# A change to a kernel

A Trainium2 kernel in raw Bass. Each change is traced through the code before it is run; then its result is given, and at the end why.

## The inputs

From the reference program:

~~~python
D_MODEL = 1024
BATCH = 1
SEQ = 256
DEPTH = 2
N_MEM = 256
EPS = 1e-6
CONV_W = 512
CONV_K = 31
POOL_W = 512
POOL_GROUPS = 4
POOL_GW = POOL_W // POOL_GROUPS
POOL_WINDOWS = (2, 4, 8, 16)
MLSTM_W = 1024
MLSTM_HEADS = 4
MLSTM_DH = MLSTM_W // MLSTM_HEADS
MLSTM_CONV_K = 4
MLSTM_CHUNK = 64
N_BRANCH = 3
IN_COLS = 2 * CONV_W + POOL_W + 4 * MLSTM_W + 2 * MLSTM_HEADS + N_BRANCH * D_MODEL
XA_HEADS = 4
XA_DH = D_MODEL // XA_HEADS
D_FF = 2816
N_EXPERTS = 8
TOP_K = 2
D_FF_EXPERT = 3584
MOE_BLOCK = 128
N_DENSE = (DEPTH + 1) // 2
N_MOE = DEPTH // 2
kernel_name = "hybrid_conv_pool_mlstm_xattn_moe"
~~~

The reference program's inputs, by name, type and shape:

~~~text
x: float32 [1, 256, 1024]
mem: float32 [1, 256, 1024]
mem_norm_g: float32 [1024]
norm_mix_g: float32 [2, 1024]
w_in: float32 [2, 1024, 8712]
b_in: float32 [2, 8712]
conv_dw_w: float32 [2, 31, 512]
conv_dw_b: float32 [2, 512]
conv_ln_g: float32 [2, 512]
conv_ln_b: float32 [2, 512]
w_conv_out: float32 [2, 512, 1024]
pool_w: float32 [2, 4, 128, 128]
pool_scale: float32 [2, 512]
w_pool_out: float32 [2, 512, 1024]
mlstm_conv_w: float32 [2, 4, 2048]
mlstm_conv_b: float32 [2, 2048]
mlstm_norm_g: float32 [2, 1024]
w_mlstm_out: float32 [2, 1024, 1024]
w_out: float32 [2, 1024, 1024]
norm_xattn_g: float32 [2, 1024]
xa_wq: float32 [2, 1024, 1024]
xa_wk: float32 [2, 1024, 1024]
xa_wv: float32 [2, 1024, 1024]
xa_wo: float32 [2, 1024, 1024]
norm_ffn_g: float32 [2, 1024]
ffn_w1: float32 [1, 1024, 2816]
ffn_w3: float32 [1, 1024, 2816]
ffn_w2: float32 [1, 2816, 1024]
router_w: float32 [1, 1024, 8]
moe_w1: float32 [1, 8, 1024, 3584]
moe_w3: float32 [1, 8, 1024, 3584]
moe_w2: float32 [1, 8, 3584, 1024]
final_norm_g: float32 [1024]
~~~

## The kernel

This version passes the check below. Parts that the changes do not touch are left out, as marked.

~~~python
from contextlib import ExitStack
import concourse.bass as bass
from concourse import mybir
F32 = mybir.dt.float32
F32R = mybir.dt.float32r
I32 = mybir.dt.int32
ALU = mybir.AluOpType
ACT = mybir.ActivationFunctionType
AX = mybir.AxisListType.X
P = 128
T = 256
TT = T // P
D = 1024
KB = D // P
# ... lines 15 to 17 left out
CB = CONV_W // P
# ... lines 19 to 21 left out
HEADS = 4
DH = D // HEADS
D_FF = 2816
NE = 8
# ... lines 26 to 43 left out
N_FFG = D_FF // T
# ... lines 45 to 52 left out
NGE = D_FFE // FG
N_EXP = 6 * NGE
ERAW = 6
SLOTS = 128
# ... lines 57 to 59 left out
def expert_chunks():
    seq = []
    for g in range(NGE):
        seq += [("w1", g, 0), ("w1", g, 1), ("w3", g, 0), ("w3", g, 1)]
        if g:
# ... lines 65 to 73 stand in the diff
        steps.append((("chunk", c), 2 if kind in ("pw", "wp", "wc") else 1))
    plan, last, n = {}, [None] * 4, 0
# ... lines 76 to 106 left out
HALF = T
class Signal:
    def __init__(self, ctx, nc, name, mixer, ffn=0, before=0):
        self.sem = ctx.enter_context(nc.semaphore(name))
        self.before, self.mixer, self.layer = before, mixer, mixer + ffn
    def at(self, layer, n):
        return layer * self.layer + (self.before + n)
    @property
    def moe(self):
        return self.before + self.layer + self.mixer
class Chain:
    def __init__(self, eng, sem, per_layer):
        self.eng, self.sem, self.per_layer, self.base, self.n = eng, sem, per_layer, 0, 0
# ... lines 120 to 125 left out
    def link(self, ins):
        self.need(self.did(ins))
def trunk(nc, w, out):
    ctx = ExitStack()
    with ctx:
        def sb(name, shape, dt=F32):
            return ctx.enter_context(nc.sbuf_tensor(name, shape, dt))
        def sem(name):
            return ctx.enter_context(nc.semaphore(name))
# ... lines 135 to 145 left out
        q_t, k_t = sb("q_t", [P, KB, T]), sb("k_t", [P, KB, T])
# ... lines 147 to 152 left out
        vb_pool = sb("vb_pool", [P, D])
# ... lines 154 to 159 left out
        ident, ones = sb("ident", [P, P]), sb("ones", [P, P])
# ... lines 161 to 181 left out
        R_MW, R_MG, R_MEMG = 0, 64, 72
        PAR_ROWS = (124, 124, 80)
        def flat2(t):
            return t[:, :, :].rearrange("p a b -> p (a b)")
        e_raw = [*raw, flat2(mem_t), area, flat2(xf)]
# ... lines 187 to 193 stand in the diff
        sel = vflat[:, 0:T].rearrange("p (t s) -> p t s", t=TT)
        x_hi, x_lo = (flat2(t)[:, 0:D].rearrange("p (k s) -> p k s", k=KB) for t in (a_hi, a_lo))
        hid_e = [tuple(flat2(t)[:, D + i * FG:D + (i + 1) * FG].rearrange("p (k s) -> p k s", k=4) for t in (a_hi, a_lo)) for i in range(2)]
# ... lines 197 to 200 left out
        x_tok, mem_tok, xn_tok = (t[:, :, :].rearrange("p (t k) n -> p t (k n)", t=TT) for t in (q_t, k_t, xf))
        junk = (flat2(cacc), flat2(c31))
        g_rows, g_first = wdk[0:KB, 0, 0:P], rstd[:, 0, 0:KB]
        x_stat, m_stat = ([small[:, f + 2 * i:f + 2 * i + 2] for i in range(3)] for f in (48, 54))
        f_stat = [small[:, f:f + n] for f, n in ((52, 4), (56, 2), (58, 2), (60, 2))]
        f_junk = [vflat[:, T + i * 512:T + (i + 1) * 512] for i in range(3)] + [flat2(z_sig)[:, D:D + 512]]
        f_tile = (flat2(cacc), flat2(c31))
        r_stat = [small[:, 48 + 2 * i:50 + 2 * i] for i in range(2)]
# ... lines 209 to 221 left out
        best, second, pick1, pick2, gap, gap_e, g1, g2 = (table(TT) for _ in range(8))
        iota8p, total, over, incl, excl, zero8 = (table(NE) for _ in range(6))
        prods = [table((1 + 3 * TT) * NE).rearrange("p (a b) -> p a b", a=1 + 3 * TT) for _ in range(N_OVER)]
# ... lines 225 to 230 stand in the diff
        wif_in = sig("wif_landed", 16 * 2)
        vb_in = sig("v_bias_landed", 16)
# ... lines 233 to 236 left out
        lo_done = sig("lo_done", N_MIX, N_FF, before=RAW)
        pe_chunk = sig("chunk_multiplied", N_MIX, N_FF, before=SPL)
        const_done = sem("constants_done")
# ... lines 240 to 246 stand in the diff
        sq_add = sig("squares_added", 2)
# ... lines 248 to 302 left out
        y_hi = sig("merged_hi", 4)
        y_lo = sig("merged_lo", 4)
# ... lines 305 to 330 left out
        def esig(name, per_block, before=0):
            e = Signal(ctx, nc, name, per_block, 0, before)
            return e
        e_landed = [sem(f"e_landed{i}") for i in range(ERAW)]
        e_hi, e_lo = esig("e_hi", N_EXP), esig("e_lo", N_EXP, ERAW)
# ... lines 336 to 357 stand in the diff
        def at_layer(a, layer):
            return a[bass.ds(layer, 1)]
# ... lines 360 to 386 left out
        def _(sp):
# ... lines 388 to 390 left out
            def params(layer):
# ... lines 392 to 409 left out
                for lane, c0 in ((0, C_I), (32, C_F)):
                    src = at_layer(w["b_in"], layer)[:, c0:c0 + HEADS].rearrange("o h -> h o")
                    sp.dma_start(if_bias[lane:lane + HEADS, :], src).then_inc(ifb_in.sem, 16)
                    src = at_layer(w["w_in"], layer)[:, :, c0:c0 + HEADS].rearrange("o (k p) n -> p (o k) n", p=P)
                    sp.dma_start(wif[:, :, lane:lane + HEADS], src).then_inc(wif_in.sem, 16)
            def load(layer, c, src):
                sp.wait_ge(hi_done.sem, hi_done.at(layer, c + 1 - RAW))
                sp.wait_ge(lo_done.sem, lo_done.at(layer, c + 1 - RAW))
                sp.dma_start(shaped(raw[c % RAW], src), src).then_inc(landed[c % RAW], 16)
# ... lines 419 to 422 left out
            sp.dma_start(mem_tok, w["mem"][0].rearrange("(t p) d -> p t d", p=P)).then_inc(mem_in, 16)
            for layer in range(DEPTH):
                for c in range(0 if layer else RAW, N_MIX):
                    load(layer, c, chunk_source(layer, c))
# ... lines 427 to 433 stand in the diff
                    sp.wait_ge(wif_split.sem, wif_split.at(layer, 2))
# ... lines 435 to 446 left out
            def expert_load(b, m, e):
# ... lines 448 to 456 left out
                src = expert_source(e, m)
# ... lines 458 to 468 left out
            def store(b):
                for n in range(2):
                    c = slice(n * 512, (n + 1) * 512)
                    sp.wait_ge(f_out.sem, f_out.at(b, n + 1))
                    sp.dma_start(out[0, 0:P, c], f_tile[0][:, c]).then_inc(out_sem, 16)
                    sp.wait_ge(f_act.sem, f_act.at(b, F_STD + n + 1))
                    sp.dma_start(out[0, P:2 * P, c], f_tile[1][:, c]).then_inc(out_sem, 16)
            with sp.Fori(0, NE - 1) as b:
# ... lines 477 to 482 stand in the diff
                with sp.If(b < more):
                    e = sp.value_load(ids[0:1, bass.ds(b, 1)], min_val=0, max_val=NE - 1)
                    for m in range(N_EXP):
                        expert_load(b, m, e)
                    store(b)
                    sp.wait_ge(out_sem, 64 * b - 64 * (NE - 2))
                    sp.sem_inc(free, 1)
            sp.wait_ge(out_sem, 64)
        @block.gpsimd
        def _(pool):
# ... lines 493 to 495 left out
            for g, win in enumerate(POOL_WINDOWS):
                last = ch.did(pool.memset(rcnt[:, g, :], 1.0 / win))
            ch.need(last)
            for g, win in enumerate(POOL_WINDOWS):
                for t in range(win - 1):
                    last = ch.did(pool.memset(rcnt[:, g, t:t + 1], 1.0 / (t + 1)))
            ch.need(last)
            pool.affine_select(out=ident[:, :], in_=ident[:, :], compare_op=ALU.not_equal, fill=1.0, base=0,
                               pattern=[[-1, P]], channel_multiplier=1).then_inc(const_done, 1)
            pool.affine_select(out=selh[:, :, :], in_=selh[:, :, :], compare_op=ALU.not_equal, fill=1.0, base=0,
                               pattern=[[-1, HEADS], [0, P]], channel_multiplier=1).then_inc(const_done, 1)
# ... lines 507 to 514 left out
            def mixer(layer):
                for hd in range(HEADS):
                    pool.wait_ge(dec_exp.sem, dec_exp.at(layer, hd + 1))
                    d = dec[:, hd % 2, :].rearrange("p (b t) -> p b t", b=3)[:, 0:3:2, :]
                    pool.affine_select(out=d, in_=d, compare_op=ALU.is_ge, fill=0.0, base=0,
                                       pattern=[[0, 2], [1, P]], channel_multiplier=-1).then_inc(dec_done.sem, 1)
# ... lines 521 to 528 left out
            pool.affine_select(out=before, in_=before, compare_op=ALU.is_gt, fill=0.0, base=0,
                               pattern=[[1, P]], channel_multiplier=-1).then_inc(e_const, 1)
            pool.iota(iota_slot, pattern=[[1, P]], base=0, channel_multiplier=0, allow_small_or_imprecise_dtypes=True).then_inc(e_const, 1)
            pool.iota(iota8, pattern=[[1, NE]], base=0, channel_multiplier=0, allow_small_or_imprecise_dtypes=True).then_inc(e_const, 1)
# ... lines 533 to 538 stand in the diff
        def read_by(key, part):
# ... lines 540 to 553 left out
        def flat(a):
            return a.rearrange("p c t -> p (c t)")
# ... lines 556 to 561 left out
        def _(act):
# ... lines 563 to 573 left out
            def square(layer, n, j, src=h):
                if in_slots(layer, n):
                    dst = flat(xf[:, 2 * j:2 * j + 2, :])
                else:
                    act.wait_ge(summed.sem, summed.at(layer, 4 * n + j - 1))
                    dst = sq[:, j % 2, :]
# ... lines 580 to 758 left out
            def first_norm():
# ... lines 760 to 773 left out
                act.sem_inc(std_done.sem, 1)
                for c in range(1, SPL):
                    split(0, c)
            def mem_std():
                act.wait_ge(mem_in, 16)
                for t in range(TT):
                    act.activation(junk[t], mem_tok[:, t, :], ACT.Square, accum_out=m_stat[0][:, t:t + 1]).then_inc(x_ss, 1)
                act.wait_ge(x_ss, 2 * TT)
                act.activation(m_stat[1], m_stat[0], ACT.Sqrt, bias=eps[:, 0:1], scale=1.0 / D).then_inc(tok_std, 1)
# ... lines 783 to 789 stand in the diff
                    act.activation(flat(mem_t[:, 2 * i:2 * i + 2, :]), ps[4 + i][:, :], ACT.Copy).then_inc(tok_c, 1)
            def mixer(layer):
# ... lines 792 to 794 left out
                act.activation(wif_hi[:, :, :], wif[:, :, :], ACT.Copy).then_inc(wif_split.sem, 1)
# ... lines 796 to 848 left out
            act.sem_inc(hi_done.sem, RAW)
# ... lines 850 to 854 left out
            def gather_hi(b):
                for i in range(2):
                    act.wait_ge(gathered.sem, gathered.at(b, i + 1))
# ... lines 858 to 869 stand in the diff
                    if g >= 2:
                        act.wait_ge(e_turned.sem, e_turned.at(b, g - 1))
                    act.activation(act_e[g % 2], ps[(2 * g) % 4][:, :], ACT.Silu).then_inc(e_silu.sem, 1)
                turned = {E_AT["w1", n + 1, 1]: n for n in range(NGE - 1)} | {E_AT["w2", NGE - 2, 1]: NGE - 1}
                if m in turned:
# ... lines 875 to 884 stand in the diff
                    else:
                        gather_hi(b + 1)
            def e_block(b, last=False):
                for t in range(SPL, N_EXP + SPL):
                    if t < N_EXP:
                        e_split(b, t)
                    e_post(b, t - SPL, last)
                    if t >= N_EXP and not last:
                        e_split(b + 1, t - N_EXP)
            for i in range(4):
                act.wait_ge(tok_t, 4 + i + 1)
                if i == 0:
# ... lines 897 to 906 stand in the diff
                        i = 2 * n + tt
                        act.wait_ge(f_mul.sem, f_mul.at(b, i + 1))
                        act.activation(f_junk[i], ps[2 * tt + n][:, :], ACT.Square, accum_out=f_stat[0][:, i:i + 1]).then_inc(f_act.sem, 1)
                act.wait_ge(f_dve.sem, f_dve.at(b, F_SUM))
                act.activation(f_stat[2], f_stat[1], ACT.Sqrt, bias=eps[:, 0:1], scale=1.0 / D).then_inc(f_act.sem, 1)
                act.wait_ge(f_dve.sem, f_dve.at(b, F_RSTD))
                for n in range(2):
                    c = slice(n * 512, (n + 1) * 512)
                    act.activation(f_tile[1][:, c], f_tile[1][:, c], ACT.Copy, scale=f_stat[3][:, 1:2]).then_inc(f_act.sem, 1)
# ... lines 916 to 929 left out
        def _(dve):
# ... lines 931 to 1347 left out
            def select(b):
# ... lines 1349 to 1351 left out
                ins.then_inc(sel_done.sem, 1)
            def gates_of(b):
                for tt in range(TT):
                    ins = dve.tensor_copy(gate_src[:, tt:tt + 1], x_gate[tt][:, bass.ds(b, 1)])
                ins.then_inc(gate_ready.sem, 1)
            def gather_lo(b):
                for i in range(2):
# ... lines 1359 to 1375 stand in the diff
                dve.wait_ge(e_pe.sem, e_pe.at(b, m + 1))
                if kind == "w3" and i == 1:
                    dve.wait_ge(e_silu.sem, e_silu.at(b, g + 1))
                    dve.tensor_tensor(act_e[g % 2], act_e[g % 2], ps[(2 * g + 1) % 4][:, :], ALU.mult).then_inc(e_gated.sem, 1)
                turned = {E_AT["w1", n + 1, 1]: n for n in range(NGE - 1)} | {E_AT["w2", NGE - 2, 1]: NGE - 1}
                if m in turned:
                    n = turned[m]
# ... lines 1383 to 1396 stand in the diff
                        e_split(b, t)
                    e_post(b, t - SPL, last)
                    if t >= N_EXP and not last:
                        e_split(b + 1, t - N_EXP)
            def route():
                def both(step):
# ... lines 1403 to 1409 stand in the diff
                    src = raw_logit if top is best else logit
                    both(lambda tt, c: dve.tensor_reduce(top[:, c], src[tt], AX, ALU.max))
                    both(lambda tt, c: dve.tensor_scalar(cand[tt], src[tt], top[:, c], None, ALU.is_equal))
                    both(lambda tt, c: dve.scalar_tensor_tensor(cand[tt], cand[tt], -float(NE), iota8p, ALU.mult, ALU.add))
# ... lines 1414 to 1420 stand in the diff
                    ins = dve.tensor_tensor(r_mask[tt], oh1[tt], oh2[tt], ALU.add)
# ... lines 1422 to 1433 stand in the diff
                both(lambda tt, c: dve.tensor_scalar(r_gate[tt], oh1[tt], g1[:, c], None, ALU.mult))
                both(lambda tt, c: dve.scalar_tensor_tensor(r_gate[tt], oh2[tt], g2[:, c], r_gate[tt], ALU.mult, ALU.add))
                ch.link(dve.tensor_copy(by_block[:, 5:7, 0:NE], by_expert[:, 5:7, :]))
# ... lines 1437 to 1443 stand in the diff
                for j in range(N_OVER):
                    ins = dve.scalar_tensor_tensor(over_oh[j], excl, float(j), over, ALU.is_equal, ALU.mult)
# ... lines 1446 to 1455 left out
                ch.link(dve.tensor_scalar(ids_f[:, NBLK + 1:NBLK + 2], incl[:, NE - 1:NE], float(NE), None, ALU.add))
                dve.tensor_copy(ids[0:1, :], ids_f[0:1, :]).then_inc(ids_done, 1)
# ... lines 1458 to 1463 stand in the diff
                    n, tt = i // 2, i % 2
                    c = slice(n * 512, (n + 1) * 512)
                    dve.wait_ge(f_act.sem, f_act.at(b, i + 1))
                    dve.tensor_tensor(f_tile[tt][:, c], ps[2 * tt + n][:, :], vb_pool[:, c], ALU.mult).then_inc(f_dve.sem, 1)
                for i in range(3):
                    gained(i)
                dve.wait_ge(f_act.sem, f_act.at(b, 4))
                dve.tensor_tensor(f_stat[1], f_stat[0][:, 0:TT], f_stat[0][:, TT:2 * TT], ALU.add).then_inc(f_dve.sem, 1)
                gained(3)
                dve.wait_ge(f_act.sem, f_act.at(b, F_STD))
                dve.reciprocal(f_stat[3], f_stat[2]).then_inc(f_dve.sem, 1)
                dve.wait_ge(f_dve.sem, f_dve.at(b, F_RSTD))
                for n in range(2):
                    c = slice(n * 512, (n + 1) * 512)
                    dve.tensor_scalar(f_tile[0][:, c], f_tile[0][:, c], f_stat[3][:, 0:1], None, ALU.mult).then_inc(f_out.sem, 1)
# ... lines 1479 to 1485 stand in the diff
            with dve.Fori(NE, NBLK) as b:
                with dve.If(b < more):
# ... lines 1488 to 1498 stand in the diff
            def three(dst, wh, wl, xh, xl, start, stop):
                pe.matmul(dst, wh, xh, start=start, stop=False, skip_group_check=True)
# ... lines 1501 to 1509 left out
            def project(layer, c, xh, xl, ready=None, blocks=KB, first=0):
# ... lines 1511 to 1514 left out
                for k in range(blocks):
                    if ready and k % 2 == 0:
                        pe.wait_ge(ready[0].sem, ready[0].at(layer, ready[1] + k // 2 + 1))
                    for i in range(outs):
                        dst = bank(("chunk", c), i // 2)[:, (i % 2) * HALF:(i % 2 + 1) * HALF]
# ... lines 1520 to 1711 left out
            def mixer(layer):
# ... lines 1713 to 1715 left out
                for c in range(N_MIX):
# ... lines 1717 to 1720 left out
                    if layer == 0 and c == 0:
# ... lines 1722 to 1728 stand in the diff
                        input_forget(layer)
# ... lines 1730 to 1755 left out
            def dense(layer):
                for j, (what, g, i) in enumerate(FF_SEQ):
# ... lines 1758 to 1773 left out
                    else:
# ... lines 1775 to 1777 left out
                        last = g == N_FFG - 1
# ... lines 1779 to 1808 left out
            def by_token(done):
                for i in range(4):
                    for k in range(4):
                        ins = pe.transpose(ps[i][:, k * P:(k + 1) * P], xf[:, 4 * (i % 2) + k, (i // 2) * P:(i // 2 + 1) * P], ident[:, :])
                    ins.then_inc(done, 1)
            by_token(tok_t)
            pe.wait_ge(mask_done, 1)
            pe.wait_ge(e_const, 6)
            for n, (lhs, tt, first, last) in enumerate(((before, 0, True, True), (ones[:, :], 0, True, False), (before, 1, False, True),
# ... lines 1818 to 1824 stand in the diff
                    for k in range(4):
# ... lines 1826 to 1829 left out
                    ins.then_inc(gathered.sem, 1)
            def turn(b, g):
                pe.wait_ge(e_gated.sem, e_gated.at(b, g + 1))
                if g:
                    pe.wait_ge(e_hid_lo.sem, e_hid_lo.at(b, g))
# ... lines 1835 to 1849 stand in the diff
                        c = slice(k * D + n * 512, k * D + (n + 1) * 512)
                        ins = three(ps[4 + n][:, :], xh[:, 2 * i + k, :], xl[:, 2 * i + k, :], wh[:, c], wl[:, c],
                                    g == 0 and i == 0 and k == 0, end and k == 1)
                        if end and (n, k) == (0, 1):
                            ins.then_inc(y_half.sem, 1)
# ... lines 1855 to 1863 stand in the diff
                        pe.wait_ge(x_lo_done.sem, x_lo_done.at(b, i + 1))
                    for k in range(4):
                        c = slice(k * FG, (k + 1) * FG)
# ... lines 1867 to 1879 stand in the diff
                        for tt in range(TT):
                            ins = pe.matmul(ps[7][:, T:T + 1], sel[:, tt, :], gate_src[:, tt:tt + 1], start=(tt == 0), stop=(tt == 1), skip_group_check=True)
                        ins.then_inc(g_turned.sem, 1)
                    if kind == "w1" and i == 1 and g:
                        turn(b, g - 1)
# ... lines 1885 to 1919 stand in the diff
                    c = slice(n * 512, (n + 1) * 512)
                    for tt in range(TT):
                        dst, s = ps[2 * tt + n][:, :], sel_t[:, tt * P:(tt + 1) * P]
                        pe.matmul(dst, s, y_hi_e[:, c], start=False, stop=False, skip_group_check=True)
                        pe.matmul(dst, s, y_lo_e[:, c], start=False, stop=True, skip_group_check=True).then_inc(f_mul.sem, 1)
# ... lines 1925 to 1928 left out
            pe.wait_ge(ids_done, 1)
            more = pe.value_load(ids[0:1, NBLK + 1:NBLK + 2], min_val=NE, max_val=NBLK)
            with pe.Fori(NE, NBLK) as b:
                with pe.If(b < more):
                    pe.wait_ge(f_out.sem, f_out.at(b, 0))
# ... lines 1934 to 1940 stand in the diff
        'pool_w', 'pool_scale', 'w_pool_out', 'mlstm_conv_w', 'mlstm_conv_b', 'mlstm_norm_g', 'w_mlstm_out', 'w_out',
# ... lines 1942 to 1957 left out
~~~

## The check

Each version is built for the chip and then run in the instruction-level simulator with its race detector on. The run must end, and the outputs must be finite and agree with the reference within bounds. A version can fail by a data race, a semaphore race, a deadlock, NaN or inf, wrong values, a read of memory that it has not written, or a refusal by the build. The simulator fills memory that was never written with NaN and refuses most reads of bytes that still belong to an earlier tile.

## Change 1, to the kernel above

~~~diff
--- before.py
+++ after.py
@@ -65,9 +65,10 @@
             seq += [("w2", g - 1, 0), ("w2", g - 1, 1)]
     return seq + [("w2", NGE - 1, 0), ("w2", NGE - 1, 1)]
 ESEQ = expert_chunks()
+SUMS_AT = 4 * ERAW
+ROWS_AT = ESEQ.index(("w1", 3, 0))
 assert len(ESEQ) == N_EXP and N_EXP % ERAW == 0 and N_EXP % SPL == 0
 E_AT = {key: m for m, key in enumerate(ESEQ)}
-SPREAD_BANKS = (4, 5, 2, 3)
 def bank_plan():
     steps = []
     for c, (kind, i) in enumerate(MIX):
@@ -187,7 +188,11 @@
         h_tok = q_t[:, :, :].rearrange("p (t k) n -> p t (k n)", t=TT)
         y_hi_e, y_lo_e = (flat2(t)[:, 0:D] for t in (b_hi, b_lo))
         sel_t = flat2(b_hi)[:, D:D + T]
-        gate_src, gate_col = flat2(k_t)[:, 0:TT], flat2(k_t)[:, 8:9]
+        x_rows, y_rows = flat2(h)[:, 0:D], flat2(h)[:, D:2 * D]
+        slot_src = flat2(k_t)[:, 16:16 + 3 * TT].rearrange("p (t c) -> p t c", t=TT)
+        gate_src, gate_col, slot_vals = slot_src[:, :, 0], flat2(k_t)[:, 8:9], flat2(k_t)[:, 40:43]
+        gate_next = slot_vals[:, 0:1]
+        spare_row, spare_neg, row_sum = (flat2(k_t)[:, f:f + 1] for f in (24, 32, 48))
         before = flat2(k_t)[:, D:D + P]
         iota_slot = flat2(k_t)[:, D + P:D + 2 * P]
         vflat = vx[:, :, :, :].rearrange("p a b c -> p (a b c)")
@@ -225,6 +230,9 @@
         over_oh = [table(NE) for _ in range(N_OVER)]
         warm = table(1)
         ids = sb("ids", [1, 16], I32)
+        take_row, add_row = sb("take_row", [P, 1], I32), sb("add_row", [P, 1], I32)
+        h_rows = nc.dram_tensor("h_rows", (T, D), F32).ap()
+        h_sums = nc.dram_tensor("h_sums", (T + SLOTS, D), F32).ap()
         ps = [ctx.enter_context(nc.psum_tensor(f"ps{i}", [P, 512], F32)) for i in range(8)]
         landed = [sem(f"raw_landed{i}") for i in range(RAW)]
         par_in = sig("params_landed", 16 * 14)
@@ -240,7 +248,6 @@
         g_t, g_c = sem("first_gain_turned"), sem("first_gain_copied")
         x_ss, tok_std, x_scaled, pair_t = sem("x_squared"), sem("token_std"), sem("x_scaled"), sem("pairs_turned")
         tok_t = sem("stream_turned")
-        m_scaled = sem("mem_scaled")
         par_t = sig("params_transposed", 1)
         par_c = sig("params_copied", 1)
         squared = sig("squared", 12)
@@ -336,22 +343,26 @@
         e_pe = esig("e_multiplied", N_EXP, SPL)
         free = sem("e_chunk_free")
         e_const = sem("e_constants")
-        logits_mul, tok_c = sem("logits"), sem("tokens_copied")
-        r_gap, r_exp, mask_done, rank_mul, ids_done = sem("gate_gap"), sem("gate_exp"), sem("mask_done"), sem("rank_sums"), sem("ids_done")
+        logits_mul, tok_c = sem("logits_and_ranks"), sem("tokens_copied")
+        mask_done, ids_done = sem("mask_and_gap_done"), sem("ids_done")
         sel_done, gate_ready = esig("selected", 1), esig("slot_gates_ready", 1)
         y_half = esig("y_half_summed", 1)
         gathered, x_hi_done, x_lo_done = esig("gathered", 2), esig("x_hi", 2), esig("x_lo", 2)
         e_silu, e_gated, e_turned = esig("e_silu", NGE), esig("e_gated", NGE), esig("e_turned", NGE)
         e_hid_hi, e_hid_lo = esig("e_hidden_hi", NGE), esig("e_hidden_lo", NGE)
-        g_turned, g_copied = esig("g_turned", 1), esig("g_copied", 1)
-        y_hi_done, y_lo_done = esig("y_hi", 2), esig("y_lo", 2, 2)
-        spread = esig("spread", 4)
-        h_added = esig("h_added", 4)
-        def fsig(name, per_tail):
-            return Signal(ctx, nc, name, per_tail, 0, -(NE - 1) * per_tail)
-        f_mul, f_act, f_dve, f_out = (fsig(n, c) for n, c in (("f_multiplied", 4), ("f_scalar_steps", 7), ("f_vector_steps", 6), ("f_normalised", 2)))
-        F_STD, F_SUM, F_RSTD = 5, 4, 6
-        fg_in = sem("final_gain_landed")
+        def fsig(name, per_tail, before=0):
+            return Signal(ctx, nc, name, per_tail, 0, before - (NE - 1) * per_tail)
+        g_turned, g_copied = fsig("g_turned", 1), fsig("g_copied", 1)
+        ye_done, y_lo_done = esig("ye_done", 2, 2), fsig("y_lo", 2)
+        rows_mul, rows_read = esig("slot_rows_summed", 1, 1), esig("slot_rows_read", 1, 1)
+        x_rows_in, y_added = esig("x_rows_landed", 16), esig("y_rows_added", 16)
+        rows_out, added = sem("rows_stored"), esig("y_rows_in_sums", 1, 1)
+        f_mul, f_act, f_dve, f_out = (fsig(n, c) for n, c in (("f_multiplied", 4), ("f_scalar_steps", 7), ("f_vector_steps", 10), ("f_normalised", 2)))
+        F_STD, F_REFILL, F_SUM, F_RSTD = 5, 4, 8, 10
+        RES_BANKS = (1, 2, 3, 4)
+        def sum_part(i):
+            return f_tile[i // 2][:, (i % 2) * 512:(i % 2 + 1) * 512]
+        tail_in = sem("final_gain_and_sums_landed")
         dve_chain, act_chain, pool_chain = sem("dve_chain"), sem("act_chain"), sem("pool_chain")
         out_sem = sem("out_stored")
         block = ctx.enter_context(nc.Block())
@@ -427,7 +438,7 @@
                     if layer and c == WO0:
                         sp.wait_ge(wif_split.sem, wif_split.moe)
                         sp.wait_ge(pw_lo.sem, pw_lo.at(layer, 1))
-                        sp.dma_start(vb_pool[:, :], w["final_norm_g"].rearrange("(o n) -> o n", o=1).broadcast_to([P, D])).then_inc(fg_in, 16)
+                        sp.dma_start(vb_pool[:, :], w["final_norm_g"].rearrange("(o n) -> o n", o=1).broadcast_to([P, D])).then_inc(tail_in, 16)
                         sp.dma_start(rw, w["router_w"][0].rearrange("(k p) e -> p k e", p=P)).then_inc(g_in, 16)
                 if layer == 0:
                     sp.wait_ge(par_t.sem, par_t.at(layer, 1))
@@ -477,6 +488,10 @@
                 expert_block(b, b)
             for m in range(SPL, N_EXP):
                 expert_load(NE - 1, m, NE - 1)
+                if m == SUMS_AT:
+                    sp.wait_ge(added.sem, added.at(NE - 1, 0))
+                    for tt in range(TT):
+                        sp.dma_start(f_tile[tt], h_sums[tt * P:(tt + 1) * P, :]).then_inc(tail_in, 16)
             store(NE - 1)
             more = sp.value_load(ids[0:1, NBLK + 1:NBLK + 2], min_val=NE, max_val=NBLK)
             with sp.Fori(NE, NBLK) as b:
@@ -533,6 +548,33 @@
             pool.iota(iota8p, pattern=[[1, NE]], base=NE, channel_multiplier=0, allow_small_or_imprecise_dtypes=True).then_inc(e_const, 1)
             pool.memset(zero8, 0.0).then_inc(e_const, 1)
             pool.memset(by_block, 0.0).then_inc(e_const, 1)
+            for tt in range(TT):
+                pool.iota(slot_src[:, tt, 1:2], pattern=[[1, 1]], base=tt * P, channel_multiplier=1, allow_small_or_imprecise_dtypes=True).then_inc(e_const, 1)
+                pool.memset(slot_src[:, tt, 2:3], 1.0).then_inc(e_const, 1)
+            pool.iota(spare_row, pattern=[[1, 1]], base=T, channel_multiplier=1, allow_small_or_imprecise_dtypes=True).then_inc(e_const, 1)
+            pool.iota(spare_neg, pattern=[[1, 1]], base=-T, channel_multiplier=-1, allow_small_or_imprecise_dtypes=True).then_inc(e_const, 1)
+            pool.sem_inc(added.sem, 1)
+            pool.wait_ge(tok_c, 8)
+            pool.dma_start(h_rows.rearrange("(t p) d -> p t d", p=P), h_tok).then_inc(rows_out, 16)
+            pool.wait_ge(tok_c, 10)
+            pool.wait_ge(g_c, 3)
+            for tt in range(TT):
+                pool.dma_start(h_sums[tt * P:(tt + 1) * P, :], f_tile[tt]).then_inc(rows_out, 16)
+            pool.dma_start(h_sums[T:T + SLOTS, :], f_tile[0]).then_inc(rows_out, 16)
+            pool.wait_ge(rows_out, 64)
+            with pool.Fori(0, NE - 1) as b:
+                pool.wait_ge(rows_read.sem, rows_read.at(b + 1, 0))
+                pool.sem_inc(free, 1)
+                pool.wait_ge(gathered.sem, gathered.at(b, 2))
+                pool.sem_inc(free, 1)
+                pool.indirect_dma_start(out=x_rows, out_offset=None, in_=h_rows, in_offset=bass.IndirectOffsetOnAxis(ap=take_row[:, 0:1], axis=0),
+                                        bounds_check=T - 1, oob_is_err=False).then_inc(x_rows_in.sem, 16)
+                pool.wait_ge(ye_done.sem, ye_done.at(b, 2))
+                pool.sem_inc(free, 1)
+                pool.indirect_dma_start(out=h_sums, out_offset=bass.IndirectOffsetOnAxis(ap=add_row[:, 0:1], axis=0), in_=y_rows, in_offset=None,
+                                        bounds_check=T + SLOTS - 1, compute_op=ALU.add).then_inc(y_added.sem, 16)
+                pool.wait_ge(y_added.sem, y_added.at(b, 16))
+                pool.sem_inc(added.sem, 1)
         GATE_NO = {AT[kind, q]: 4 * n + q for n, kind in enumerate(("gb", "gc", "ga")) for q in range(4)}
         def bank(key, part=0):
             return ps[PLAN[key][part][0]]
@@ -783,7 +825,7 @@
             def mem_scale():
                 act.wait_ge(x_scaled, TT + 1)
                 for t in range(TT):
-                    act.activation(mem_tok[:, t, :], mem_tok[:, t, :], ACT.Copy, scale=m_stat[2][:, t:t + 1]).then_inc(m_scaled, 1)
+                    act.activation(mem_tok[:, t, :], mem_tok[:, t, :], ACT.Copy, scale=m_stat[2][:, t:t + 1]).then_inc(tok_std, 1)
             def mem_copy():
                 for i in range(4):
                     act.wait_ge(pair_t, KB // 2 + i + 1)
@@ -858,12 +900,16 @@
                     act.activation(x_hi[:, 4 * i:4 * i + 4, :].rearrange("p k s -> p (k s)"), ps[7 - i][:, :], ACT.Copy).then_inc(x_hi_done.sem, 1)
             def e_post(b, m, last=False):
                 kind, g, i = ESEQ[m]
+                if m == N_EXP - 1 and not last:
+                    act.wait_ge(y_half.sem, y_half.at(b, 1))
+                    act.activation(y_rows[:, 0:512], ps[4][:, :], ACT.Copy, scale=gate_col).then_inc(ye_done.sem, 1)
+                    return
                 if m == N_EXP - 1:
                     act.wait_ge(g_copied.sem, g_copied.at(b, 1))
                     act.wait_ge(y_half.sem, y_half.at(b, 1))
-                    act.activation(y_hi_e[:, 0:512], ps[4][:, :], ACT.Copy, scale=gate_col).then_inc(y_hi_done.sem, 1)
+                    act.activation(y_hi_e[:, 0:512], ps[4][:, :], ACT.Copy, scale=gate_col).then_inc(ye_done.sem, 1)
                     act.wait_ge(e_pe.sem, e_pe.at(b, m + 1))
-                    act.activation(y_hi_e[:, 512:D], ps[5][:, :], ACT.Copy, scale=gate_col).then_inc(y_hi_done.sem, 1)
+                    act.activation(y_hi_e[:, 512:D], ps[5][:, :], ACT.Copy, scale=gate_col).then_inc(ye_done.sem, 1)
                     return
                 act.wait_ge(e_pe.sem, e_pe.at(b, m + 1))
                 if kind == "w1" and i == 1:
@@ -875,10 +921,13 @@
                     n = turned[m]
                     act.wait_ge(e_turned.sem, e_turned.at(b, n + 1))
                     act.activation(hid_e[n % 2][0].rearrange("p k s -> p (k s)"), ps[6][:, :], ACT.Copy).then_inc(e_hid_hi.sem, 1)
-                if (kind, g, i) == ("w3", 0, 1):
+                if last and (kind, g, i) == ("w3", 0, 1):
                     act.wait_ge(g_turned.sem, g_turned.at(b, 1))
                     act.activation(gate_col, ps[7][:, T:T + 1], ACT.Copy)
                     act.activation(sel_t, ps[7][:, 0:T], ACT.Copy).then_inc(g_copied.sem, 1)
+                if (kind, g, i) == ("w3", 1, 1) and not last:
+                    act.wait_ge(rows_read.sem, rows_read.at(b, 0))
+                    act.activation(gate_col, gate_next, ACT.Copy)
                 if m == E_AT["w2", NGE - 2, 1]:
                     if last:
                         act.activation(warm, eps[:, 0:1], ACT.Sqrt)
@@ -897,10 +946,13 @@
                     act.wait_ge(x_scaled, TT + 2)
                 act.activation(h_tok[:, i // 2, (i % 2) * 512:(i % 2 + 1) * 512], ps[i][:, :], ACT.Copy,
                                scale=r_stat[1][:, i // 2:i // 2 + 1]).then_inc(tok_c, 1)
-            act.wait_ge(r_gap, 1)
-            act.activation(gap_e, gap, ACT.Exp).then_inc(r_exp, 1)
+            act.wait_ge(mask_done, 2)
+            act.activation(gap_e, gap, ACT.Exp).then_inc(tok_std, 1)
             e_split(0, SPL - 1)
             gather_hi(0)
+            for i in range(2):
+                act.wait_ge(tok_t, 8 + i + 1)
+                act.activation(sum_part(i), ps[RES_BANKS[i]][:, :], ACT.Copy).then_inc(tok_c, 1)
             def tail(b):
                 for n in range(2):
                     for tt in range(TT):
@@ -1359,17 +1411,26 @@
                     dve.wait_ge(x_hi_done.sem, x_hi_done.at(b, i + 1))
                     lo(x_lo[:, 4 * i:4 * i + 4, :].rearrange("p k s -> p (k s)"), ps[7 - i][:, :],
                        x_hi[:, 4 * i:4 * i + 4, :].rearrange("p k s -> p (k s)")).then_inc(x_lo_done.sem, 1)
-            def add_spread(b):
-                for n in range(4):
-                    dve.wait_ge(spread.sem, spread.at(b, n + 1))
-                    t = flat(h[:, 2 * n:2 * n + 2, :])
-                    dve.tensor_tensor(t, t, ps[SPREAD_BANKS[n]][:, :], ALU.add).then_inc(h_added.sem, 1)
+            def slot_rows(b, src):
+                dve.wait_ge(rows_mul.sem, rows_mul.at(b, 0))
+                ch.link(dve.tensor_copy(slot_vals, src))
+                ch.link(dve.scalar_tensor_tensor(row_sum, slot_vals[:, 2:3], spare_neg, slot_vals[:, 1:2], ALU.mult, ALU.add))
+                ch.link(dve.tensor_tensor(row_sum, row_sum, spare_row, ALU.add))
+                dve.tensor_copy(take_row[:, 0:1], row_sum).then_inc(rows_read.sem, 1)
+            def slot_gates(b):
+                dve.wait_ge(added.sem, added.at(b, 0))
+                dve.wait_ge(rows_read.sem, rows_read.at(b, 0))
+                ch.link(dve.tensor_copy(add_row[:, 0:1], take_row[:, 0:1]))
             def e_post(b, m, last=False):
                 kind, g, i = ESEQ[m]
+                if m == N_EXP - 1 and not last:
+                    dve.wait_ge(e_pe.sem, e_pe.at(b, m + 1))
+                    dve.tensor_scalar(y_rows[:, 512:D], ps[5][:, :], gate_col, None, ALU.mult).then_inc(ye_done.sem, 1)
+                    return
                 if m == N_EXP - 1:
                     dve.wait_ge(g_copied.sem, g_copied.at(b, 1))
                     for n in range(2):
-                        dve.wait_ge(y_hi_done.sem, y_hi_done.at(b, n + 1))
+                        dve.wait_ge(ye_done.sem, ye_done.at(b, n + 1))
                         c = slice(n * 512, (n + 1) * 512)
                         dve.scalar_tensor_tensor(y_lo_e[:, c], ps[4 + n][:, :], gate_col, as_f32(y_hi_e[:, c]), ALU.mult, ALU.subtract).then_inc(y_lo_done.sem, 1)
                     return
@@ -1383,14 +1444,14 @@
                     dve.wait_ge(e_hid_hi.sem, e_hid_hi.at(b, n + 1))
                     lo(hid_e[n % 2][1].rearrange("p k s -> p (k s)"), ps[6][:, :], hid_e[n % 2][0].rearrange("p k s -> p (k s)")).then_inc(e_hid_lo.sem, 1)
                 if (kind, g, i) == ("w3", 1, 1) and not last:
-                    dve.wait_ge(g_turned.sem, g_turned.at(b, 1))
+                    slot_gates(b)
                     dve.wait_ge(gathered.sem, gathered.at(b, 2))
                     select(b + 1)
                     gates_of(b + 1)
+                if m == ROWS_AT + 1 and not last:
+                    slot_rows(b + 1, ps[7][:, 0:3])
                 if m == E_AT["w2", NGE - 2, 1] and not last:
                     gather_lo(b + 1)
-                if (kind, g, i) == ("w1", 0, 1):
-                    add_spread(b)
             def e_block(b, last=False):
                 for t in range(SPL, N_EXP + SPL):
                     if t < N_EXP:
@@ -1403,7 +1464,7 @@
                     for tt in range(TT):
                         ins = step(tt, slice(tt, tt + 1))
                     ch.link(ins)
-                dve.wait_ge(e_const, 6)
+                dve.wait_ge(e_const, 12)
                 dve.wait_ge(logits_mul, 1)
                 raw_logit = [ps[5][:, tt * NE:(tt + 1) * NE] for tt in range(TT)]
                 for top, pick, one in ((best, pick1, oh1), (second, pick2, oh2)):
@@ -1414,7 +1475,7 @@
                     both(lambda tt, c: dve.tensor_reduce(pick[:, c], cand[tt], AX, ALU.min))
                     both(lambda tt, c: dve.tensor_scalar(one[tt], iota8, pick[:, c], None, ALU.is_equal))
                     if top is best:
-                        dve.wait_ge(tok_std, 3)
+                        dve.wait_ge(tok_std, 3 + TT)
                         dve.reciprocal(r_stat[1], r_stat[0]).then_inc(x_scaled, 1)
                         both(lambda tt, c: dve.scalar_tensor_tensor(logit[tt], one[tt], -3e38, raw_logit[tt], ALU.mult, ALU.add))
                 for tt in range(TT):
@@ -1422,12 +1483,12 @@
                 ins.then_inc(mask_done, 1)
                 ch.link(dve.tensor_tensor(gap, second, best, ALU.subtract))
                 dve.wait_ge(x_scaled, TT + 2)
-                dve.tensor_tensor(gap, gap, r_stat[1], ALU.mult).then_inc(r_gap, 1)
-                dve.wait_ge(rank_mul, 1)
+                dve.tensor_tensor(gap, gap, r_stat[1], ALU.mult).then_inc(mask_done, 1)
+                dve.wait_ge(logits_mul, 2)
                 both(lambda tt, c: dve.tensor_copy(r_rank[tt], ps[5][:, 16 + tt * NE:16 + (tt + 1) * NE]))
                 ch.link(dve.tensor_copy(by_block[:, 0:5, 0:NE], by_expert[:, 0:5, :]))
                 select(0)
-                dve.wait_ge(r_exp, 1)
+                dve.wait_ge(tok_std, 4 + TT)
                 ch.link(dve.tensor_scalar(g1, gap_e, 1.0, None, ALU.add))
                 ch.link(dve.reciprocal(g1, g1))
                 ch.link(dve.tensor_tensor(g2, gap_e, g1, ALU.mult))
@@ -1437,7 +1498,6 @@
                 gates_of(0)
             def further_blocks():
                 ch.link(dve.tensor_copy(total, ps[5][:, 32:32 + NE]))
-                dve.sem_inc(y_lo_done.sem, 2)
                 ch.link(dve.tensor_scalar(over, total, float(SLOTS), None, ALU.is_gt))
                 ch.link(dve.tensor_tensor_scan(incl, zero8, over, 0.0, ALU.add, ALU.add))
                 ch.link(dve.tensor_tensor(excl, incl, over, ALU.subtract))
@@ -1458,6 +1518,12 @@
             route()
             gather_lo(0)
             e_split(0, SPL - 1)
+            dve.sem_inc(ye_done.sem, 2)
+            dve.sem_inc(f_dve.sem, F_REFILL)
+            for i in range(2, 4):
+                dve.wait_ge(tok_t, 8 + i + 1)
+                dve.tensor_copy(sum_part(i), ps[RES_BANKS[i]][:, :]).then_inc(g_c, 1)
+            slot_rows(0, ps[5][:, 64:67])
             further_blocks()
             def tail(b):
                 def gained(i):
@@ -1479,7 +1545,7 @@
             with dve.Fori(0, NE - 1) as b:
                 e_block(b)
             e_block(NE - 1, True)
-            dve.wait_ge(fg_in, 16)
+            dve.wait_ge(tail_in, 16 + 16 * TT)
             tail(NE - 1)
             dve.wait_ge(ids_done, 1)
             more = dve.value_load(ids[0:1, NBLK + 1:NBLK + 2], min_val=NE, max_val=NBLK)
@@ -1488,11 +1554,14 @@
                     dve.wait_ge(g_turned.sem, g_turned.at(b, 0))
                     select(b)
                     gates_of(b)
+                    dve.wait_ge(out_sem, 64 * b - 64 * (NE - 1))
+                    dve.wait_ge(f_act.sem, f_act.at(b, 0))
+                    for i in range(4):
+                        dve.tensor_copy(sum_part(i), ps[i][:, :]).then_inc(f_dve.sem, 1)
                     for m in range(SPL):
                         e_split(b, m)
                     gather_lo(b)
                     e_block(b, True)
-                    dve.wait_ge(out_sem, 64 * b - 64 * (NE - 1))
                     tail(b)
         @block.tensor
         def _(pe):
@@ -1722,7 +1791,7 @@
                         pe.wait_ge(h_ff.sem, 4)
                         params(0, 7)
                     if layer == 0 and c == MEM_STEPS[-1]:
-                        pe.wait_ge(m_scaled, TT)
+                        pe.wait_ge(tok_std, 2 + TT)
                         pe.wait_ge(par_c.sem, 1)
                         turn_pairs(mem_tok, 4, pair_t)
                     if c == GATE_ROWS:
@@ -1818,7 +1887,7 @@
                                                         (ones[:, :], 0, True, False), (ones[:, :], 1, False, True))):
                 c = 16 + NE * (0, 1, 1, 2, 2)[n]
                 ins = pe.matmul(ps[5][:, c:c + NE], lhs, r_mask[tt], start=(n == 0), stop=last, skip_group_check=True)
-            ins.then_inc(rank_mul, 1)
+            ins.then_inc(logits_mul, 1)
             def gather(b):
                 pe.wait_ge(sel_done.sem, sel_done.at(b, 1))
                 for i in range(2):
@@ -1835,15 +1904,16 @@
                 for k in range(4):
                     ins = pe.transpose(ps[6][:, k * P:(k + 1) * P], act_e[g % 2][:, k * P:(k + 1) * P], ident[:, :])
                 ins.then_inc(e_turned.sem, 1)
-            def e_chunk(b, m):
+            def e_chunk(b, m, over):
                 kind, g, i = ESEQ[m]
                 pe.wait_ge(e_lo.sem, e_lo.at(b, m + 1))
                 wh, wl = w_hi[m % SPL], w_lo[m % SPL]
                 if kind == "w2":
                     if i == 0:
                         pe.wait_ge(e_hid_lo.sem, e_hid_lo.at(b, g + 1))
-                        if g == 0:
-                            pe.wait_ge(h_added.sem, h_added.at(b, 2))
+                        if g == 0 and not over:
+                            pe.wait_ge(ye_done.sem, ye_done.at(b, 0))
+                            pe.wait_ge(g_c, 3)
                     xh, xl = hid_e[g % 2]
                     end = m == N_EXP - 1
                     for n, k in [(n, k) for n in range(2) for k in range(2)] if end else [(n, k) for k in range(2) for n in range(2)]:
@@ -1855,9 +1925,14 @@
                 else:
                     up = kind == "w3"
                     if i == 0:
-                        if g == 1:
-                            pe.wait_ge(h_added.sem, h_added.at(b, 3 + up))
-                        elif g > 1:
+                        if g < 2:
+                            if over:
+                                pe.wait_ge(f_dve.sem, f_dve.at(b, F_REFILL))
+                            elif g:
+                                pe.wait_ge(*((tok_c, 10), (g_c, 2))[up])
+                            elif up:
+                                pe.wait_ge(tok_c, 9)
+                        else:
                             s = (e_silu, e_gated)[up]
                             pe.wait_ge(s.sem, s.at(b, g - 1))
                     if g == 0 and not up:
@@ -1867,13 +1942,12 @@
                         ins = three(ps[(2 * g + up) % 4][:, :], x_hi[:, 4 * i + k, :], x_lo[:, 4 * i + k, :], wh[:, c], wl[:, c],
                                     i == 0 and k == 0, i == 1 and k == 3)
                 ins.then_inc(e_pe.sem, 1)
-            def e_block(b, last=False):
+            def e_block(b, last=False, over=False):
                 for m, (kind, g, i) in enumerate(ESEQ):
-                    e_chunk(b, m)
-                    if (kind, g, i) == ("w1", 0, 1):
-                        pe.wait_ge(y_lo_done.sem, y_lo_done.at(b, 0))
-                        spread_out(spread.sem)
-                    if (kind, g, i) == ("w3", 0, 1):
+                    e_chunk(b, m, over)
+                    if m == ROWS_AT and not last:
+                        slot_rows(b + 1, ps[7][:, 0:3])
+                    if last and (kind, g, i) == ("w3", 0, 1):
                         for tt in range(TT):
                             pe.transpose(ps[7][:, tt * P:(tt + 1) * P], sel[:, tt, :], ident[:, :])
                         pe.wait_ge(gate_ready.sem, gate_ready.at(b, 1))
@@ -1885,35 +1959,38 @@
                     if (kind, g, i) == ("w2", NGE - 2, 1):
                         turn(b, NGE - 1)
                         if not last:
-                            pe.wait_ge(g_copied.sem, g_copied.at(b, 1))
-                            gather_next(b)
+                            turn_rows(b)
                     if last and (kind, g, i) == ("w2", NGE - 2, 1):
-                        pe.wait_ge(h_added.sem, h_added.at(b, 4))
-                        for tt in range(TT):
-                            for j in range(KB):
-                                pe.matmul(ps[2 * tt + j // 4][:, (j % 4) * P:(j % 4 + 1) * P], h[:, j, tt * P:(tt + 1) * P], ident[:, :],
-                                          start=(j % 4 == 0), stop=False, skip_group_check=True)
-            def spread_out(done):
-                for n in range(4):
-                    for i in range(2):
-                        c = (2 * n + i) * P
-                        dst = ps[SPREAD_BANKS[n]][:, i * T:(i + 1) * T]
-                        pe.matmul(dst, y_hi_e[:, c:c + P], sel_t, start=(i == 0), stop=False, skip_group_check=True)
-                        ins = pe.matmul(dst, y_lo_e[:, c:c + P], sel_t, start=False, stop=True, skip_group_check=True)
-                    ins.then_inc(done, 1)
-            def gather_next(b):
-                pe.wait_ge(sel_done.sem, sel_done.at(b + 1, 1))
+                        if over:
+                            pe.wait_ge(f_dve.sem, f_dve.at(b, F_REFILL))
+                        else:
+                            pe.wait_ge(tail_in, 16 + 16 * TT)
+                        for j in range(4):
+                            pe.matmul(ps[j][:, :], ident[:, :], sum_part(j), start=True, stop=False, skip_group_check=True)
+            def slot_rows(b, dst):
+                pe.wait_ge(sel_done.sem, sel_done.at(b, 1))
+                pe.wait_ge(gate_ready.sem, gate_ready.at(b, 1))
+                for tt in range(TT):
+                    ins = pe.matmul(dst, sel[:, tt, :], slot_src[:, tt, :], start=(tt == 0), stop=(tt == 1), skip_group_check=True)
+                ins.then_inc(rows_mul.sem, 1)
+            def turn_rows(b):
+                pe.wait_ge(x_rows_in.sem, x_rows_in.at(b, 16))
                 for i in range(2):
                     if i:
                         pe.wait_ge(e_hid_lo.sem, e_hid_lo.at(b, NGE))
                     for k in range(4):
-                        for tt in range(TT):
-                            c = (4 * i + k) * P
-                            ins = pe.matmul(ps[7 - i][:, k * P:(k + 1) * P], h_tok[:, tt, c:c + P], sel[:, tt, :],
-                                            start=(k == 0 and tt == 0), stop=(tt == 1), skip_group_check=True)
+                        c = (4 * i + k) * P
+                        ins = pe.transpose(ps[7 - i][:, k * P:(k + 1) * P], x_rows[:, c:c + P], ident[:, :])
                     ins.then_inc(gathered.sem, 1)
             pe.wait_ge(tok_c, 8)
             gather(0)
+            pe.wait_ge(tok_std, 3 + TT)
+            for n in range(4):
+                for j in range(4):
+                    k = 4 * (n % 2) + j
+                    ins = pe.transpose(ps[RES_BANKS[n]][:, j * P:(j + 1) * P], h[:, k, (n // 2) * P:(n // 2 + 1) * P], ident[:, :])
+                ins.then_inc(tok_t, 1)
+            slot_rows(0, ps[5][:, 64:67])
             def tail(b):
                 for n in range(2):
                     pe.wait_ge(y_lo_done.sem, y_lo_done.at(b, n + 1))
@@ -1934,7 +2011,7 @@
                     pe.wait_ge(g_copied.sem, g_copied.at(b, 0))
                     pe.wait_ge(e_hid_lo.sem, e_hid_lo.at(b, 0))
                     gather(b)
-                    e_block(b, True)
+                    e_block(b, True, True)
                     tail(b)
     return nc
 _INS = ['x', 'mem', 'mem_norm_g', 'norm_mix_g', 'w_in', 'b_in', 'conv_dw_w', 'conv_dw_b', 'conv_ln_g', 'conv_ln_b', 'w_conv_out',
~~~

### Trace

1. Hunks in order.
- Constants `SUMS_AT`, `ROWS_AT` added; `SPREAD_BANKS` removed.
- Views: `x_rows`/`y_rows` over `h`; `slot_src`, `slot_vals`, `gate_next`, `spare_row`, `spare_neg`, `row_sum` in `k_t`.
- `take_row`, `add_row` (I32 SBUF); DRAM `h_rows`, `h_sums`.
- `m_scaled`, `r_gap`, `r_exp`, `rank_mul` folded into `tok_std`, `mask_done`, `logits_mul`; `spread`, `h_added` removed; `ye_done`, `rows_mul`, `rows_read`, `x_rows_in`, `y_added`, `added`, `rows_out`, `tail_in` added; `f_dve` now 10 per tail.
- SP loads `f_tile` from `h_sums` in the last block.
- Pool: six more constants, initial stores, a loop of gather and accumulate DMAs.
- ACT: `y_rows` half, `gate_col` from `gate_next`, two `sum_part` copies.
- DVE: `slot_rows`, `slot_gates`, the other `y_rows` half, two `sum_part` copies, over-block refill.
- PE: new bank waits, `slot_rows`, `turn_rows`, `RES_BANKS` transposes, identity matmuls of `sum_part`.

2. Signal arithmetic. `at(b, n)` is `b * per_block + before + n`. `ye_done` starts at 2 by `dve.sem_inc(ye_done.sem, 2)` and gains 2 per block, so PE's `at(b, 0)` = 2b+2 means the previous block's ps4 and ps5 are read, and Pool's `at(b, 2)` = 2b+4 means both halves of this block. In block 7 DVE waits 17 and 18 against 16 from earlier. `f_dve` counts 4 refills, 3 products, sum = 8 = `F_SUM`, product, reciprocal = 10 = `F_RSTD`. `e_const` is 6 + 2*2 + 2 = 12. These close.

3. Merged semaphores. Is a `tok_std` wait ambiguous? All increments come from ACT: 2, then TT for `mem_scale`, then the stream's standard deviation (3+TT), then `gap_e` (4+TT). Each wait uses the shifted count. `mask_done` is DVE only and `logits_mul` PE only. No fault.

4. PSUM at the start of block 0. RES_BANKS (1,2,3,4) are copied with `tok_c` 9, 10 and, granting one earlier `g_c` increment, `g_c` 2, 3. PE writes ps1 after `tok_c` 9, ps2 after 10, ps3 after `g_c` 2, ps4 after `g_c` 3. `ye_done` is raised before DVE reads ps5 for `slot_rows(0, ...)` and `total`; can chunk 8 write ps5 too soon? Chunk 8 waits `e_lo.at(0, 9)`, whose split DVE issues in `e_block`, after `further_blocks()`. VectorE is strict FIFO, so that closes it. PE's own slot-row write to ps5 waits `gate_ready`, after DVE's rank copy.

5. `x_rows` and `y_rows`. The gather for b+1 waits `gathered.at(b, 2)`, so the old rows have been turned. For b=0, `tok_c` 10 and `g_c` 3 prove every transpose of `h` finished. Unused slots get row T+p, which `oob_is_err=False` with bound T-1 should skip; they retain finite old `h` data, and gate 0 makes their result zero. In the accumulate, each slot names a different row, as the Trainium skill's DMA page requires (unique destination indices). The next accumulate is held by `y_added.at(b, 16)`. `y_rows` is rewritten only after DVE passed `added.at(b, 0)` in `slot_gates`. Closed.

6. Tail. SP waits `added.at(7, 0)` = 8: one initial and seven adds. `tail_in` = 16 + 32 = 48 guards PE's identity matmuls and DVE's tail. Over blocks wait for stores (`out_sem`) and `f_act.at(b, 0)` before refilling `f_tile`; PE waits `F_REFILL`. Closed.

7. New DVE dependent chain. `slot_rows` runs:
`ch.link(dve.tensor_copy(slot_vals, src))`
`ch.link(dve.scalar_tensor_tensor(row_sum, slot_vals[:, 2:3], spare_neg, slot_vals[:, 1:2], ...))`
`ch.link(dve.tensor_tensor(row_sum, row_sum, spare_row, ALU.add))`
`dve.tensor_copy(take_row[:, 0:1], row_sum)`.
Each reads what the one before wrote, so each needs a completed wait. The Trainium skill's VectorE page says the pipeline drain does not make a same-engine read-after-write safe, and its measured failure is exactly a [P,1] result consumed by the next op.

8. Does `ch.link` still wait inside a runtime loop? `link` is `self.need(self.did(ins))`, and `Chain` keeps Python fields `base, n = 0, 0` with `per_layer`. `did` and `need` are left out; the shape shown is a count returned by `did` and waited for by `need`. The body is traced once: `with dve.Fori(0, NE - 1) as b:` then `e_block(b)`. Nothing printed in `e_block`, `slot_gates`, `slot_rows` or around the loop makes `ch.base` depend on `b`. The old `e_block` and `tail` print no `ch` use inside such a loop; they use b-dependent signals, such as DVE waiting on its own `f_dve.at(b, F_RSTD)`.

9. Numbers. Let the chain stand at C before the loop. One trip links four instructions: `add_row` copy (C+1), `slot_vals` (C+2), first `row_sum` (C+3), second (C+4). In trip b=0 the waits for C+2, C+3, C+4 really hold. After that trip the semaphore is C+4. In trip b=1 the `slot_vals` copy raises it to C+6, but the traced wait is still >= C+2, already met. The next op may read `slot_vals` while the copy is in flight; likewise for `row_sum` twice. Trips 2 to 6 are the same.

10. Does another wait order those pairs? Between the `slot_vals` copy and the `scalar_tensor_tensor` only the chain wait stands; `rows_mul` precedes both. The `take_row` copy follows `row_sum` with only the chain wait. Nothing else closes them. Trip 0 runs clean, so the exposure first appears at `slot_rows(2, ...)` in trip 1.

11. Other neighbours. ACT's `gate_col` copy precedes its use by many PE round trips ending in `y_half`. ACT's read of `gate_next` at chunk 7 precedes DVE's rewrite at chunk 17 through later `e_hi` to `e_lo` to `e_pe`. `take_row` is rewritten only after PE consumed the gathered rows. No further fault.

12. Weighing. Queue cycles and bank conflicts close on printed waits. The exposed place is the DVE chain inside `Fori`: waits fixed at trace time lose force from the second trip, leaving unordered accesses to `slot_vals` and `row_sum`. A race detector should report that before any wrong row index shows in the output. The remaining doubt is the unprinted body of `did` and `need`. The forecast is a data race.

Verdict before the run: it fails with a data race (chance of passing: 27 in 100).

### Result

The version failed with a data race.

~~~text
RaceCondition: Single-core race (core 0)
READ(k_t) without proper synchronization with prior op WRITE(k_t) which is DVE instruction #1270, but this READ is only synchronized with DVE instructions through #1265.
Prior Instruction I-6470 : DVE TensorCopy wait:S[slot_rows_summed]>=R[DVE_tmp_6467] out=[dt.float32@k_t_set+40:[[2048, 128], [1, 3]]] in=[dt.float32@ps7_set:[[512, 128], [1, 3]]]  update:S[dve_chain]++1
Current Instruction I-6472 : DVE TensorScalarPtr wait:S[dve_chain]>=556 out=[dt.float32@k_t_set+48:[[2048, 128], [1, 1]]] in=[dt.float32@k_t_set+42:[[2048, 128], [1, 1]], dt.float32@k_t_set+32:[[2048, 128], [1, 1]], dt.float32@k_t_set+41:[[2048, 128], [1, 1]]] op0=AluOpType.mult reverse0=False op1=AluOpType.add reverse1=False apply_transpose=False is_tensor_scalar_addr=False is_scalar_tensor_tensor=True is_tensor_tensor_scan=False negate_second_output=False  update:S[dve_chain]++1
~~~

## Trying a fix

Steps 7 to 10 found it. The message's pair is `slot_vals` (k_t+40) written by I-6470 and read by I-6472, behind the fixed `dve_chain>=556`. The repair needs counts that move with `b`; `rows_read` can supply them, without another semaphore. `slot_gates` also raises the chain inside `Fori`.

~~~diff
--- before.py
+++ after.py
@@ -355,5 +355,5 @@
         g_turned, g_copied = fsig("g_turned", 1), fsig("g_copied", 1)
         ye_done, y_lo_done = esig("ye_done", 2, 2), fsig("y_lo", 2)
-        rows_mul, rows_read = esig("slot_rows_summed", 1, 1), esig("slot_rows_read", 1, 1)
+        rows_mul, rows_read = esig("slot_rows_summed", 1, 1), esig("slot_rows_read", 4, 4)
         x_rows_in, y_added = esig("x_rows_landed", 16), esig("y_rows_added", 16)
         rows_out, added = sem("rows_stored"), esig("y_rows_in_sums", 1, 1)
@@ -1414,12 +1414,15 @@
             def slot_rows(b, src):
                 dve.wait_ge(rows_mul.sem, rows_mul.at(b, 0))
-                ch.link(dve.tensor_copy(slot_vals, src))
-                ch.link(dve.scalar_tensor_tensor(row_sum, slot_vals[:, 2:3], spare_neg, slot_vals[:, 1:2], ALU.mult, ALU.add))
-                ch.link(dve.tensor_tensor(row_sum, row_sum, spare_row, ALU.add))
+                dve.tensor_copy(slot_vals, src).then_inc(rows_read.sem, 1)
+                dve.wait_ge(rows_read.sem, rows_read.at(b, -3))
+                dve.scalar_tensor_tensor(row_sum, slot_vals[:, 2:3], spare_neg, slot_vals[:, 1:2], ALU.mult, ALU.add).then_inc(rows_read.sem, 1)
+                dve.wait_ge(rows_read.sem, rows_read.at(b, -2))
+                dve.tensor_tensor(row_sum, row_sum, spare_row, ALU.add).then_inc(rows_read.sem, 1)
+                dve.wait_ge(rows_read.sem, rows_read.at(b, -1))
                 dve.tensor_copy(take_row[:, 0:1], row_sum).then_inc(rows_read.sem, 1)
             def slot_gates(b):
                 dve.wait_ge(added.sem, added.at(b, 0))
                 dve.wait_ge(rows_read.sem, rows_read.at(b, 0))
-                ch.link(dve.tensor_copy(add_row[:, 0:1], take_row[:, 0:1]))
+                dve.tensor_copy(add_row[:, 0:1], take_row[:, 0:1])
             def e_post(b, m, last=False):
                 kind, g, i = ESEQ[m]
~~~

Each `slot_rows(b)` now raises `rows_read` four times. Its waits are 4b+1, 4b+2 and 4b+3, and every `at(b, 0)` elsewhere becomes 4b+4, after `take_row`. Only DVE raises it, in order, so later increments cannot race. The `add_row` copy reaches Pool through DVE's later `ye_done`. The main risk is a second fault in the DMA, PSUM or unused-slot paths that the early stop hid; a pass is moderately likely. Chance of passing: 66 in 100.

The patched version passed the check.

The run confirms that counts growing with `b` order the three pairs in `slot_rows`; the patched version was not run on a chip. This cures the fault and keeps the gather and accumulate design. `slot_gates` drops its chain wait: the copy of `take_row` still waits for `rows_read.at(b, 0)`, and Pool for `ye_done`. That hunk was not tested alone. No further place to mend shows in the printed code.

## Why change 1 failed

The deciding rule: a dependent read needs a wait that cannot pass before the prior write of that same trip is done, or an explicit drain between the two. The message shows it, with a constant as the target of the chain wait and a register for the `slot_rows_summed` wait.

Before the change, `e_post` and `tail` printed no chain link in such a loop, and `tail` waited on `f_dve` counts that move with `b`.

A chip can be harmed too: the Trainium skill's VectorE page reports stale same-engine reads despite the drain.

The trace in hindsight. The forecast was right, by the right cause. Steps 8 to 10 decided it.

Step 8 rested on the left-out `did` and `need`; the printed constant in the message settles that doubt. That trip 1 is the first occurrence stays likely, since the message names no trip. Step 4 also relied on unprinted values: one earlier `g_c` increment and the value of `SPL`.

Step 7 goes too far in "its measured failure is exactly a [P,1] result consumed by the next op". The page's VectorE cases are a `tensor_reduce` statistic used as a per-partition scalar operand and a `tensor_copy` of the tail of a tile just written; here `slot_vals` and `row_sum` are tensor inputs and the scalar is `spare_neg`. The page's general warning still covers them.

The patched version passed, so the check found no second fault behind the first.

To carry over. When dependent instructions move into a runtime loop, check that each wait between them cannot pass before the write of that same trip is done. On a semaphore that only rises, a count fixed while tracing can order them only in the first trip, so the target has to grow with the loop variable.
